# A change to a kernel

A Trainium2 kernel in Tile. Each change is traced through the code before it is run; then its result is given, and at the end why.

## The inputs

From the reference program:

~~~python
D_MODEL = 1024
BATCH = 1
SEQ = 1024
DEPTH = 1
GRID_W = 64
D_MIX = D_MODEL
D_CONV = D_MIX // 2
D_ATTN = D_MIX - D_CONV
HEAD_DIM = 64
N_HEADS = D_ATTN // HEAD_DIM
CONV_WIDTH = 31
NA_ROWS = 8
NA_COLS = 16
D_FF = -(-8 * D_MODEL // (3 * 256)) * 256
D_IN = 2 * D_CONV + 3 * D_ATTN
EPS = 1e-6
kernel_name = "hybrid_conformer_conv_neighbourhood_attn_block"
_drawn_inputs = setup_inputs
def setup_inputs(seed: int = 0) -> dict:
    key = jax.random.key(seed)
    ks = jax.random.split(key, 16)
    f32 = jnp.float32
    n = lambda k, shape, s: (jax.random.normal(k, shape, f32) * s).astype(f32)
    return {
        "x": n(ks[0], (BATCH, SEQ, D_MODEL), 1.0),
        "norm1_g": 1.0 + n(ks[1], (DEPTH, D_MODEL), 0.02),
        "w_in": n(ks[2], (DEPTH, D_MODEL, D_IN), D_MODEL ** -0.5),
        "q_norm_g": 1.0 + n(ks[3], (DEPTH, HEAD_DIM), 0.02),
        "k_norm_g": 1.0 + n(ks[4], (DEPTH, HEAD_DIM), 0.02),
        "rpb": n(ks[5], (DEPTH, N_HEADS, 2 * NA_ROWS - 1, 2 * NA_COLS - 1), 0.1),
        "dw_kernel": n(ks[6], (DEPTH, CONV_WIDTH, D_CONV), CONV_WIDTH ** -0.5),
        "dw_bias": n(ks[7], (DEPTH, D_CONV), 0.02),
        "conv_ln_g": 1.0 + n(ks[8], (DEPTH, D_CONV), 0.02),
        "conv_ln_b": n(ks[9], (DEPTH, D_CONV), 0.02),
        "w_out": n(ks[10], (DEPTH, D_MIX, D_MODEL), D_MIX ** -0.5),
        "norm2_g": 1.0 + n(ks[11], (DEPTH, D_MODEL), 0.02),
        "w_gate": n(ks[12], (DEPTH, D_MODEL, D_FF), D_MODEL ** -0.5),
        "w_up": n(ks[13], (DEPTH, D_MODEL, D_FF), D_MODEL ** -0.5),
        "w_down": n(ks[14], (DEPTH, D_FF, D_MODEL), D_FF ** -0.5),
    }
def setup_inputs(seed=0):
    import zlib
    import numpy as np
    out = dict(_drawn_inputs(seed))
    spreads = {}
    factors = {'norm1_g': 5.151,
     'q_norm_g': 8.0,
     'k_norm_g': 8.0,
     'rpb': 5.783,
     'dw_bias': 11.391,
     'conv_ln_g': 19.796,
     'conv_ln_b': 19.197,
     'norm2_g': 4.093}
    for name, (base, spread) in spreads.items():
        noise = np.random.default_rng([zlib.crc32(name.encode()), seed]).standard_normal(out[name].shape)
        drawn = base * np.exp(spread * noise) if base else spread * noise
        out[name] = __import__('jax').numpy.asarray(drawn.astype(out[name].dtype))
    for name, factor in factors.items():
        out[name] = (out[name] * factor).astype(out[name].dtype)
    return out
~~~

## The kernel

This version passes the check below. Parts that the changes do not touch are left out, as marked.

~~~python
import numpy as np
import concourse.bass as bass
import concourse.tile as tile
from concourse import bacc, bass_utils, mybir
F32 = mybir.dt.float32
F32R = mybir.dt.float32r
AF = mybir.ActivationFunctionType
OP = mybir.AluOpType
PSUM = bass.MemoryType.PSUM
P = 128
D = 1024
S = 1024
KB = D // P
DC = 512
NH = 8
HD = 64
CW = 31
FF = 2816
FB = FF // P
EPS = 1e-6
NEG = -1e30
GW = 64
AR = 12
SIDE = (16, 17, 18, 19, 20, 21, 22)
WIN = ((0, 24, 8), (8, 32, 0), (24, 32, 0), (40, 24, 0))
def layout(v):
    f = {k: np.asarray(a)[0] for k, a in v.items()}
    w_in = f["w_in"]
    ag = w_in[:, :2 * DC].reshape(KB, P, 8, P).transpose(2, 1, 0, 3)
    qkv = w_in[:, 2 * DC:].reshape(4, 2, P, 3, 512).transpose(3, 0, 2, 1, 4)
    gu = np.stack([f["w_gate"], f["w_up"]]).reshape(2, KB, P, FB, P).transpose(3, 0, 2, 1, 4)
    wd = f["w_down"].reshape(FB, P, D)
    par = np.concatenate([
        f["norm1_g"].reshape(KB, P).T,
        f["dw_kernel"].reshape(CW, 4, P).transpose(2, 1, 0).reshape(P, 4 * CW),
        f["dw_bias"].reshape(4, P).T,
        f["conv_ln_g"].reshape(4, P).T,
        f["conv_ln_b"].reshape(4, P).T,
        np.concatenate([f["q_norm_g"]] * 2)[:, None],
        np.concatenate([f["k_norm_g"]] * 2)[:, None],
        f["norm2_g"].reshape(KB, P).T,
    ], axis=1)
    xt = f["x"].T.reshape(4, 2, P, 2, 512).transpose(3, 0, 2, 1, 4)
    out = {
        "x": f["x"],
        "xp": f["x"].reshape(2, 8, 4, 16, D).transpose(4, 0, 2, 3, 1).reshape(KB, P, S),
        "xt": xt,
        "xa": np.concatenate([xt[0, 0, :, 0, :256], f["norm1_g"][:2 * P].reshape(2, P).T], axis=1),
        "ag": ag.reshape(8, P, KB * P),
        "qkv": qkv.reshape(3, 4, P, 1024),
        "wo": f["w_out"],
        "gu": gu.reshape(FB, 2, P, KB * P),
        "wd": wd,
        "rpb": f["rpb"],
        "par": par,
    }
    return {k: np.ascontiguousarray(a) for k, a in out.items()}
def body(tc, a):
    from contextlib import ExitStack
    with ExitStack() as ctx:
        build(ctx, tc, a)
def build(ctx, tc, a):
    nc = tc.nc
    pe, act, dve, pool = nc.tensor, nc.scalar, nc.vector, nc.gpsimd
    sb = ctx.enter_context(tc.tile_pool(name="sb", bufs=1))
    ps = ctx.enter_context(tc.tile_pool(name="ps", bufs=1, space=PSUM))
    ctx.enter_context(tc.manual_schedule())
    dr = ctx.enter_context(tc.tile_pool(name="dr", bufs=1, space=bass.MemoryType.DRAM))
    def T(tag, shape, bufs, name, dt=F32):
        return sb.tile(shape, dt, tag=tag, bufs=bufs, name=name)
    def G(name, dt=F32):
        return T("G", [P, 1024], 21, name, dt)
    def R(name):
        return T("R", [P, 1024], 4, name)
    def H(name, dt=F32):
        return T("H", [P, 4096], 7, name, dt)
    def ST(name, dt=F32):
        return T("st", [P, 512], 5, name, dt)
    def SM(name, n=8):
        return T("sm", [P, 8], 12, name)[:, :n]
    def mm(name):
        return ps.tile([P, 512], F32, tag="mm", bufs=4, name=name)
    def tp(name):
        return ps.tile([P, 512], F32, tag="tp", bufs=2, name=name)
    def cv(name):
        return ps.tile([P, 1024], F32, tag="cv", bufs=1, name=name)
    def split(hi, lo, src, sub=(pool,)):
        act.copy(hi, src)
        n = src.shape[-1] // len(sub)
        for i, eng in enumerate(sub):
            sl = slice(i * n, (i + 1) * n)
            eng.tensor_tensor(*[w[..., sl] for w in (lo, src, hi.bitcast(F32))], OP.subtract)
    def mac(acc, l, r, start, stop):
        (lh, ll), (rh, rl) = l, r
        pe.matmul(acc, lh, rh, start=start, stop=False, skip_group_check=True)
        pe.matmul(acc, lh, rl, start=False, stop=False, skip_group_check=True)
        pe.matmul(acc, ll, rh, start=False, stop=stop, skip_group_check=True)
    def lr(w):
        return w[:, :512], w[:, 512:]
    woven = []
    def weave():
        if woven:
            woven.pop(0)()
    def unravel():
        while woven:
            weave()
    chunks, raws = [], {}
    pos = [0, 0]
    def want(src, name, dst, sub=(pool,)):
        chunks.append((src, name, dst, sub))
    def issue():
        if pos[0] < len(chunks):
            src, name, _, _ = chunks[pos[0]]
            if pos[0] not in raws:
                raws[pos[0]] = R(name + "r")
            d = raws[pos[0]]
            if len(src.shape) == 3:
                d = d.rearrange("p (k m) -> p k m", k=src.shape[1])
            sl = slice(512 if name == "wk0" else 0, None)
            nc.sync.dma_start(d[:, sl], src[:, sl])
            pos[0] += 1
    def take(n=1, ahead=True):
        for _ in range(n):
            i = pos[1]
            while pos[0] <= i:
                issue()
            _, _, dst, sub = chunks[i]
            hi, lo = dst()
            split(hi, lo, raws.pop(i), sub)
            pos[1] += 1
            if ahead and pos[0] < i + 4:
                issue()
    def take_parts(jobs, n=4, sub=pool):
        i = pos[1]
        hi, lo = chunks[i][2]()
        w = 1024 // n
        def part(o):
            sl = slice(o, o + w)
            split(hi[:, sl], lo[:, sl], raws[i][:, sl], (sub,))
            if o + w == 1024:
                raws.pop(i)
                issue()
        pos[1] += 1
        jobs.extend(lambda o=o: part(o) for o in range(0, 1024, w))
    def g_pair(name, into):
        def dst():
            hl = (G(name + "h", F32R), G(name + "l", F32R))
            into.append(hl)
            return hl
        return dst
    def quad(name, into):
        held, n = [], [0]
        def dst():
            if not held:
                held.append(H(name, F32R))
            o = n[0] * 2048
            n[0] += 1
            hl = (held[0][:, o:o + 1024], held[0][:, o + 1024:o + 2048])
            into.append(hl)
            return hl
        return dst
# ... lines 162 to 164 left out
    for k2 in range(4):
        want(a["qkv"][1, k2], f"wk{k2}", wkq if k2 < 2 else g_pair(f"wk{k2}", wn[1]), (dve, pool))
    for c in range(4):
        for i in (1, 0):
# ... lines 169 to 173 left out
    def wo_dst(d, k0):
        def dst():
            if (d, k0 // 4) == (1, 1):
                if not woq:
                    woq.append(H(f"wo{d}{k0}", F32R))
                o = k0 % 4 * 1024
                hl = (woq[0][:, o:o + 1024], woq[0][:, o + 1024:o + 2048])
            else:
                hl = (G(f"wo{d}{k0}h", F32R), G(f"wo{d}{k0}l", F32R))
            for j in range(2):
                wo[d, k0 + j] = [w[:, j * 512:(j + 1) * 512] for w in hl]
            return hl
        return dst
    for d in range(2):
        for k0 in (4, 6, 0, 2):
            want(a["wo"][k0 * P:(k0 + 2) * P, d * 512:(d + 1) * 512].rearrange("(k p) m -> p k m", p=P),
                 f"wo{d}{k0}", wo_dst(d, k0), (pool,) * 4 if d == 0 and k0 < 4 else (dve,) if d == 1 else (pool,))
    hT = [[H(f"hT{h}{w}", F32R).rearrange("p (k s) -> p k s", s=512) for w in range(2)] for h in range(2)]
    x_t, xr = {}, {}
    FIRST, SECOND, ALL = slice(0, 256), slice(256, 512), slice(0, 512)
    def load_x(t):
        x_t[t] = G(f"x{t}")
        nc.sync.dma_start(x_t[t], a["x"][t * P:(t + 1) * P, :])
    def load_xt(h, kp, sl):
        if (h, kp) not in xr:
            xr[h, kp] = G(f"xt{h}{kp}").rearrange("p (k s) -> p k s", s=512)
        ks = slice(1, 2) if (h, kp, sl) == (0, 0, FIRST) else slice(0, 2)
        nc.sync.dma_start(xr[h, kp][:, ks, sl], a["xt"][h, kp][:, ks, sl])
    xr[0, 0] = G("xt00").rearrange("p (k s) -> p k s", s=512)
    raws[0] = R("wk0r")
    ones = ST("ones")[:, :P]
    ident = T("ident", [P, P], 1, "ident")
    par = T("par", [P, 154], 1, "par")
    one = T("one", [P, 1], 1, "one")
    xa = ST("xa")[:, :258]
    nc.sync.dma_start(xa, a["xa"])
    nc.scalar.dma_start(raws[0][:, :512], chunks[0][0][:, :512])
    nc.scalar.dma_start(par, a["par"])
    for kp in range(4):
        load_xt(0, kp, FIRST)
        if kp < 3:
            issue()
        load_xt(0, kp, SECOND)
    g1 = par[:, 0:8]
    dwk = par[:, 8:132].rearrange("p (c t) -> p c t", t=CW)
    dwb, lng, lnb = par[:, 132:136], par[:, 136:140], par[:, 140:144]
    qg, kg, g2 = par[:, 144:145], par[:, 145:146], par[:, 146:154]
    eps = T("eps", [P, 1], 1, "eps")
    dve.memset(eps, EPS)
    dve.memset(one, 1.0)
    warm = SM("warm", 1)
    act.activation(warm, eps, AF.Sqrt)
    pool.memset(ones, 1.0)
    run_up = tp("up")
    for _ in range(9):
        pe.matmul(run_up[:, :P], ones, ones, start=True, stop=True)
    pool.affine_select(ident, ones, pattern=[[-1, P]], compare_op=OP.is_equal, fill=0.0,
                       base=0, channel_multiplier=1)
    qgs = T("qgs", [P, 1], 1, "qgs")
    t1 = [dr.tile([NH, 16, 15, ncol], F32, name=f"t1{ty}") for ty, ncol in enumerate((24, 32, 24))]
    tf = {(rh, ty): dr.tile([16, 8, NH, AR * t1[ty].shape[-1]], F32, name=f"tf{rh}{ty}")
          for rh in range(2) for ty in range(3)}
    def rstd_of(ss, scale, name):
        n = ss.shape[-1]
        sd = SM(name + "d", n)
        act.activation(sd, ss, AF.Sqrt, bias=eps, scale=scale)
        r = SM(name + "r", n)
        dve.reciprocal(r, sd)
        return r
    r1 = T("r1", [P, 8], 1, "r1")
    def h_split(h, k, sl):
        src, g = xr[h, k // 2][:, k % 2, sl], g1[:, k:k + 1]
        if (h, sl) == (0, FIRST) and k < 2:
            g = xa[:, 256 + k:257 + k]
            if k == 0:
                src = xa[:, :256]
        hi, lo = [w[:, k, sl] for w in hT[h]]
        act.activation(hi, src, AF.Copy, scale=g)
        dve.scalar_tensor_tensor(lo, src, g, hi.bitcast(F32), OP.mult, OP.subtract)
    def bn_sum(t, ss=None):
        st, mv = T("bn", [P, 2, 6], 2, f"sb{t}"), SM(f"sv{t}", 2)
        ss = SM(f"s1{t}", 1) if ss is None else ss
        for i in range(2):
            dve.bn_stats(st[:, i], x_t[t][:, i * 512:(i + 1) * 512])
        dve.bn_aggr(mv, st)
        dve.scalar_tensor_tensor(ss, mv[:, 0:1], mv[:, 0:1], mv[:, 1:2], OP.mult, OP.add)
        return ss, 1.0
    def sq_sum(t, ss=None):
        ss = SM(f"s1{t}", 1) if ss is None else ss
        act.activation(cv(f"j{t}"), x_t[t], AF.Square, accum_out=ss)
        return ss, 1.0 / D
    def stats1(t):
        root1(t, *(bn_sum if t % 2 else sq_sum)(t))
    def root1(t, ss, scale):
        n = ss.shape[-1]
        sd = SM(f"sd1{t}", n)
        act.activation(sd, ss, AF.Sqrt, bias=eps, scale=scale)
        dve.reciprocal(r1[:, t:t + n], sd)
    rb = []
    def r_rows(h):
        if not rb:
            rb.append(G("rb"))
        pt = tp(f"rb{h}")
        for i in range(4):
            pe.transpose(pt[:, i * P:(i + 1) * P], r1[:, 4 * h + i:4 * h + i + 1].to_broadcast([P, P]), ident)
        dve.tensor_copy(rb[0][:, h * 512:(h + 1) * 512], pt)
    def nat(n, t, bank=mm):
        z = bank(f"z{n}{t}")
        h, o = divmod(t * P, 512)
        for k in range(KB):
            mac(z, [q[:, k, o:o + P] for q in hT[h]],
                [q[:, (k % 2) * 512:(k % 2) * 512 + 512] for q in wn[n][k // 2]], k == 0, k == KB - 1)
            weave()
        return z
    u = []
    def span(t):
        lo, hi = max(0, 15 - t), min(S, S + 15 - t)
        return slice(lo, hi), slice(lo + t - 15, hi + t - 15)
    def conv_taps():
        for c in range(4):
            while len(u) <= c or not u[c][1]:
                yield False
            uc = u[c][0]
            acc = cv(f"cv{c}")
            dve.tensor_scalar(acc, uc, dwk[:, c, 15:16], dwb[:, c:c + 1], op0=OP.mult, op1=OP.add)
            yield True
            for t in range(CW):
                if t != 15 and t not in SIDE:
                    o, i = span(t)
                    dve.scalar_tensor_tensor(acc[:, o], uc[:, i], dwk[:, c, t:t + 1], acc[:, o], OP.mult, OP.add)
                    yield True
            for _ in range(2 * len(SIDE)):
                if len(aside) <= c or not aside[c][1]:
                    side()
            dve.tensor_tensor(uc, acc, aside[c][0], OP.add)
            yield True
    aside = []
    def side_taps():
        for c in range(4):
            while len(u) <= c or not u[c][1]:
                yield
            uc = u[c][0]
            pa = G(f"pa{c}")
            aside.append([pa, False])
            for n, t in enumerate(SIDE):
                o, i = span(t)
                if n == 0:
                    pool.memset(pa[:, S - 1:], 0.0)
                    act.activation(pa[:, o], uc[:, i], AF.Copy, scale=dwk[:, c, t:t + 1])
                else:
                    pr = G(f"pr{c}{t}")
                    act.activation(pr[:, o], uc[:, i], AF.Copy, scale=dwk[:, c, t:t + 1])
                    pool.tensor_tensor(pa[:, o], pa[:, o], pr[:, o], OP.add)
                aside[c][1] = n == len(SIDE) - 1
                yield
    sides = side_taps()
    def side():
        next(sides, None)
    conv = conv_taps()
    def pump(n):
        for _ in range(n):
            if not next(conv, False):
                return
    qT, kT = H("qT").rearrange("p (c s) -> p c s", s=S), H("kT").rearrange("p (c s) -> p c s", s=S)
    def head_sq(n, t, z):
        sq, ss = ST(f"sq{n}{t}"), SM(f"s{n}{t}")
        r = r1[:, t:t + 1]
        if n == 1 and t < 4:
            act.activation(sq, z, AF.Square, scale=r)
            dve.tensor_reduce(ss, sq.rearrange("p (h d) -> p h d", d=HD), mybir.AxisListType.X, OP.add)
        else:
            for h in range(NH):
                act.activation(sq[:, h * HD:(h + 1) * HD], z[:, h * HD:(h + 1) * HD], AF.Square, scale=r,
                               accum_out=ss[:, h:h + 1])
        sd = SM(f"d{n}{t}")
        act.activation(sd, ss, AF.Sqrt, bias=eps, scale=1.0 / HD)
        return sd
    def head_scale(n, t, z, sd):
        r = SM(f"r{n}{t}")
        dve.reciprocal(r, sd)
        zn = ST(f"zn{n}{t}")
        dve.scalar_tensor_tensor(zn.rearrange("p (h d) -> p h d", d=HD), z.rearrange("p (h d) -> p h d", d=HD),
                                 r1[:, t:t + 1], r[:, :, None].to_broadcast([P, NH, HD]), OP.mult, OP.mult)
        return zn
    def head_T(n, t, zn):
        pt = tp(f"zt{n}{t}")
        for c in range(4):
            pe.transpose(pt[:, c * P:(c + 1) * P], zn[:, c * P:(c + 1) * P], ident)
        if n == 0:
            q5 = qT.rearrange("p c (h b j i) -> p c h b j i", h=2, b=4, j=16)
            p5 = pt.rearrange("p (c i b j) -> p c i b j", c=4, i=2, j=16)
            for i in range(2):
                act.activation(q5[:, :, t // 4, :, :, 2 * (t % 4) + i], p5[:, :, i], AF.Copy, scale=qgs)
        else:
            act.activation(kT[:, :, t * P:(t + 1) * P], pt.rearrange("p (c s) -> p c s", s=P), AF.Copy, scale=kg)
    vd = dr.tile([S, 512], F32, name="vd")
    def value_out(t, z):
        vs = ST(f"vs{t}")
        act.activation(vs, z, AF.Copy, scale=r1[:, t:t + 1])
        nc.scalar.dma_start(vd[t * P:(t + 1) * P, :], vs)
    pend = []
    def step(post=None, n_taps=4):
        todo = pend[:]
        pend.clear()
        if post is not None:
            pend.append(post)
        behind()
        for f in todo:
            f(n_taps)
        if not todo:
            pump(n_taps)
        side()
    def head_post(n, t, z, lag=7):
        def f(n_taps):
            sd = head_sq(n, t, z)
            pump(2 + {(1, 5): 3, (0, 1): 2}.get((n, t), 0))
            zn = head_scale(n, t, z, sd)
            pump(1)
            woven.extend([lambda: None] * lag)
            woven.append(lambda: head_T(n, t, zn))
        return f
    def glu_step(c, h, part, accs, extra=None):
        acc = accs[part] = mm(f"gl{c}{h}{part}")
        w = [q.rearrange("p (k m) -> p k m", m=P) for q in wag[1 - part, c][0]]
        for k in range(KB):
            mac(acc, [q[:, k, :] for q in w], [q[:, k, :] for q in hT[h]], k == 0, k == KB - 1)
            weave()
        if extra:
            extra(0)
        def gate(n_taps):
            sg = accs["sg"] = ST(f"sg{c}{h}")
            row = rb[0][:, h * 512:(h + 1) * 512]
            dve.tensor_tensor(sg, acc, row, OP.mult)
            act.activation(sg, sg, AF.Sigmoid)
            pump(2 if (c, h) == (1, 0) else 1)
            dve.tensor_tensor(sg, sg, row, OP.mult)
            pump(n_taps - 2)
        def val(n_taps):
            if h == 0:
                u.append([G(f"u{c}"), False])
            dve.tensor_tensor(u[c][0][:, h * 512:(h + 1) * 512], acc, accs["sg"], OP.mult)
            u[c][1] = h == 1
            pump(3)
        step((gate, val)[part])
    aside_dma = []
    def bias_tables():
        neg = G("neg")
        pool.memset(neg, NEG)
        def fill1(ty):
            n = 15 * t1[ty].shape[-1]
            nc.sync.dma_start(t1[ty].rearrange("h j u b -> (h j) (u b)"), neg[:, :n])
        def fill2(rh, ty):
            n = 3 * AR * t1[ty].shape[-1] if ty != 1 else 2 * AR * 32
            for o in range(0, NH * AR * t1[ty].shape[-1], n):
                w = min(n, NH * AR * t1[ty].shape[-1] - o)
                nc.sync.dma_start(tf[rh, ty].rearrange("j i h c -> (j i) (h c)")[:, o:o + w], neg[:, :w])
        def run(ty, j):
            b0, shift = ((max(j - 8, 0), 15), (j, 7), (min(j, 8), 7))[ty]
            o = b0 - j + shift
            nc.sync.dma_start(t1[ty][:, j, :, b0:b0 + 16], a["rpb"][:, :, o:o + 16])
        def rows_of(rh, ty, i):
            ncol = t1[ty].shape[-1]
            a0 = max(i - 4, 0) if rh == 0 else min(i, 4)
            u0 = a0 - i + (7 if rh == 0 else 3)
            nc.sync.dma_start(tf[rh, ty][:, i, :, a0 * ncol:(a0 + 8) * ncol],
                              t1[ty][:, :, u0:u0 + 8, :].rearrange("h j u b -> j h (u b)"))
        for ty in (0, 2, 1):
            fill1(ty)
        for ty in (0, 2, 1):
            aside_dma.extend(lambda ty=ty, j=j: run(ty, j) for j in range(16))
            for rh in range(2):
                aside_dma.append(lambda rh=rh, ty=ty: fill2(rh, ty))
        for ty in (0, 2, 1):
            for rh in range(2):
                aside_dma.extend(lambda rh=rh, ty=ty, i=i: rows_of(rh, ty, i) for i in range(8))
    def behind(n=6):
        for _ in range(n):
            if aside_dma:
                aside_dma.pop(0)()
    def project(n, t, post):
        z = nat(n, t)
        step(post(n, t, z))
    zs = [mm(f"z1{t}") for t in range(4)]
    def four(kp, js, ts):
        for j, t in ((j, t) for j in js for t in ts):
            k = 2 * kp + j
            mac(zs[t], [q[:, k, t * P:(t + 1) * P] for q in hT[0]],
                [q[:, j * 512:(j + 1) * 512] for q in wn[1][kp]], k == 0, k == KB - 1)
    def first_two(j):
        for part in range(2):
            for t in range(2):
                hi, lo = [q[:, j, t * P:(t + 1) * P] for q in hT[0]]
                wh, wl = [q[:, j * 512:(j + 1) * 512] for q in wn[1][0]]
                if part == 0:
                    pe.matmul(zs[t], hi, wh, start=j == 0, stop=False, skip_group_check=True)
                    pe.matmul(zs[t], lo, wh, start=False, stop=False, skip_group_check=True)
                else:
                    pe.matmul(zs[t], hi, wl, start=False, stop=False, skip_group_check=True)
    for kp in range(4):
        parts = []
        take_parts(parts, 2, dve)
        for j in range(2):
            h_split(0, 2 * kp + j, FIRST)
            parts[j]()
        for j in range(2):
            h_split(0, 2 * kp + j, SECOND)
# ... lines 480 to 485 left out
        if kp < 3:
            if kp > 0:
                four(kp, (0, 1), (0, 1))
            four(kp, (0, 1), (2, 3))
    dve.tensor_scalar(qgs, qg, HD ** -0.5, None, op0=OP.mult)
    take(1, False)
    ss = SM("s123", 2)
# ... lines 493 to 510 left out
    glu_step(0, 0, 0, accs)
    for k in range(4, KB):
        h_split(1, k, ALL)
    ss = SM("s14", 4)
    for t in range(4, 8):
        bn_sum(t, ss[:, t - 4:t - 3])
    act.activation(ss, ss, AF.Sqrt, bias=eps)
    dve.reciprocal(r1[:, 4:], ss)
    glu_step(0, 0, 1, accs)
    accs = {}
    glu_step(0, 1, 0, accs)
    glu_step(0, 1, 1, accs, lambda _: r_rows(1))
    for t in range(4, 8):
        project(1, t, head_post)
        if t in (4, 6):
            take()
        if t == 4:
            bias_tables()
    for c in range(1, 4):
        for h in range(2):
            accs = {}
            for part in range(2):
                glu_step(c, h, part, accs)
                if c < 3 and part == 0 or c == 3 and (h, part) != (1, 1):
                    take(2 if c == 3 and h == part == 0 else 1)
    for t in range(8):
        project(0, t, head_post)
        if t % 2 == 0:
            take()
    def table(rh, ty):
        n = AR * t1[ty].shape[-1]
        src = tf[rh, ty].rearrange("j i h c -> (j i) (h c)")
        if rh == 0 and ty == 0:
            parts = [(G(f"tab{k}")[:, :n * min(3, NH - 3 * k)], 3 * k) for k in range(3)]
        else:
            parts = [(H(f"tab{rh}{ty}")[:, :NH * n], 0)]
        heads = []
        for w, h0 in parts:
            nc.sync.dma_start(w, src[:, h0 * n:h0 * n + w.shape[-1]])
            heads += [w[:, o:o + n] for o in range(0, w.shape[-1], n)]
        return heads
    vwt, vw = {}, {}
    def load_vw(cb, *gs):
        c0, ncol, _ = WIN[cb]
        if gs[0] % 2 == 0:
            vwt[cb, gs[0] // 2] = G(f"vw{cb}{gs[0]}").rearrange("p (g d) -> p g d", d=512)
        w = vwt[cb, gs[0] // 2]
        for r in range(4):
            nc.sync.dma_start(w[r * ncol:(r + 1) * ncol, gs[0] % 2:gs[-1] % 2 + 1, :],
                              vd.rearrange("(g r c) d -> r c g d", r=4, c=GW)[r, c0:c0 + ncol, gs[0]:gs[-1] + 1, :])
        for g in gs:
            vw[cb, g] = w[:4 * ncol, g % 2, :]
    k4 = kT.rearrange("p c (r w) -> p c r w", w=GW)
    order = [(rh, cb) for cb in (0, 3, 1, 2) for rh in range(2)]
    tab, et, es, pTs, os_, sums, pp, mx, cvs = {}, {}, {}, {}, {}, {}, {}, {}, {}
    at = []
    def score_mm(i):
        s_, hp = divmod(i, 4)
        rh, cb = order[s_]
        t = rh * 4 + cb
        c0, ncol, _ = WIN[cb]
        s2 = cv(f"s{i}") if i > 0 and i % 2 == 0 else None
        out = []
        for hh in range(2):
            s = (mm(f"s{i}{hh}") if s2 is None else lr(s2)[hh])[:, :AR * ncol]
            pe.matmul(s, qT[hh * HD:(hh + 1) * HD, hp, t * P:(t + 1) * P],
                      k4[hh * HD:(hh + 1) * HD, hp, rh * 4:rh * 4 + AR, c0:c0 + ncol], start=True, stop=True)
            out.append(s)
        return out
    def score_max(i, hh, s):
        s_, hp = divmod(i, 4)
        rh, cb = order[s_]
        if i not in es:
            et[i] = G(f"e{i}").rearrange("p (h n) -> p h n", h=2)
            es[i] = et[i][:, :, :AR * WIN[cb][1]]
            sums[i] = SM(f"rs{i}", 2)
        mx[i, hh] = SM(f"mx{i}{hh}", 1)
        dve.tensor_tensor_reduce(out=es[i][:, hh], in0=s[hh], in1=tab[rh, cb][2 * hp + hh], scale=-1.0,
                                 scalar=3.0e38, op0=OP.add, op1=OP.min, accum_out=mx[i, hh])
    def score_exp(i, hh):
        e = es[i][:, hh]
        act.activation(e, e, AF.Exp, bias=mx.pop((i, hh)), scale=-1.0, accum_out=sums[i][:, hh:hh + 1])
    def both(i, s):
        for hh in range(2):
            score_max(i, hh, s)
            score_exp(i, hh)
    def score_norm(i):
        rs = sums.pop(i)
        dve.reciprocal(rs, rs)
        for hh in range(2):
            pool.tensor_scalar(es[i][:, hh], es[i][:, hh], rs[:, hh:hh + 1], 1.0, op0=OP.mult, op1=OP.mult)
    def flip(i):
        s_, hp = divmod(i, 4)
        m = 4 * WIN[order[s_][1]][1]
        if i % 2 == 0:
            cvs[i] = cv(f"p{i}")
        pp[i] = lr(cvs[i]) if i % 2 == 0 else [mm(f"p{i}{hh}") for hh in range(2)]
        for hh, pt in enumerate(pp[i]):
            for g in range(3):
                pe.transpose(pt[:m, g * P:(g + 1) * P], es[i][:, hh, g * m:(g + 1) * m], ident)
    def flip_out(i, hh=None):
        m = 4 * WIN[order[i // 4][1]][1]
        w = et[i][:m, :, :384]
        pTs[i] = [w[:, h].rearrange("p (n q) -> p n q", q=P) for h in range(2)]
        if hh is None:
            dve.tensor_copy(w, cvs[i].rearrange("p (h n) -> p h n", h=2)[:m, :, :384])
        else:
            act.copy(w[:, hh], pp[i][hh][:m, :384])
    def weigh(i):
        s_, hp = divmod(i, 4)
        rh, cb = order[s_]
        if hp == 0:
            os_[s_] = tp(f"o{s_}").rearrange("p (c q) -> p c q", c=4)
        for g in range(3):
            for hh in range(2):
                c = (2 * hp + hh) * HD
                pe.matmul(os_[s_][hh * HD:(hh + 1) * HD, hp], vw[cb, rh + g][:, c:c + HD], pTs[i][hh][:, g],
                          start=g == 0, stop=g == 2)
    def half(name):
        w = H(name, F32R).rearrange("p (w k s) -> p w k s", w=2, s=512)
        return w[:, 0], w[:, 1]
    def at_of(s_):
        rh, cb = order[s_]
        return [w[:, :, cb * P:cb * P + P] for w in at[rh]]
    def evac_hi(s_):
        if not at:
            at.extend(half(f"at{h}") for h in range(2))
        act.copy(at_of(s_)[0], os_[s_])
    def evac_lo(s_):
        hi, lo = at_of(s_)
        dve.tensor_tensor(lo, os_[s_], hi.bitcast(F32), OP.subtract)
    def value(t):
        z = nat(2, t, mm if t < 6 else tp)
        step(lambda n_taps: (value_out(t, z), pump(n_taps)))
    jobs = []
    def load_window(cb):
        load_vw(cb, 0, 1)
        load_vw(cb, 2, 3)
    for t in range(6):
        value(t)
        if t == 2:
            while aside_dma:
                behind()
            tab[0, 0] = table(0, 0)
        if t == 3:
            tab[1, 0] = table(1, 0)
            tab[0, 3] = table(0, 2)
    act.activation(warm, eps, AF.Exp)
    s0 = score_mm(0)
    both(0, s0)
    pump(200)
    value(6)
    load_vw(0, 0, 1)
    load_vw(0, 2)
    s1, s3 = score_mm(1), score_mm(3)
    step()
    score_norm(0)
    both(1, s1)
    both(3, s3)
    score_norm(1)
    def second():
        both(2, score_mm(2))
        score_norm(2)
    woven.extend([second] + [lambda: None] * 3 + [lambda: flip(0)])
    value(7)
    flip_out(0)
    step()
    load_vw(0, 3)
    load_window(3)
    tab[1, 3] = table(1, 2)
    xd = dr.tile([KB, P, S], F32, name="xd")
    cm, xT, acc = [], {}, {}
    OUTER, INNER = "outer", "inner"
    def cols(w, sel):
        if sel == OUTER:
            return w.rearrange("p (b q) -> p b q", b=4)[:, 0:4:3]
        return w[:, P:3 * P] if sel == INNER else w
    def proj(m, h, ks, sel=None, every=1):
        out = cols(acc[m, h], sel)
        for n, k in enumerate(ks):
            r = [cols(w[:, k % 4], sel) for w in (cm if k < 4 else at)[h]]
            mac(out, [w[:, m % 4 * P:m % 4 * P + P] for w in wo[m // 4, k]], r, k == 4 and sel != INNER, k == 3)
            if n % every == every - 1:
                weave()
    def conv_T(t):
        y = cv(f"y{t}")[:, :512] if t in (0, 3) else tp(f"y{t}")
        for c in range(4):
            pe.transpose(y[:, c * P:(c + 1) * P], u[c][0][:, t * P:(t + 1) * P], ident)
        return y
    cs = {}
    def conv_stats(t, y):
        st6, mv, sd = SM(f"bs{t}", 6), SM(f"bm{t}", 2), SM(f"bd{t}", 1)
        dve.bn_stats(st6, y)
        dve.bn_aggr(mv, st6)
        act.activation(sd, mv[:, 1:2], AF.Sqrt, bias=eps)
        cs[t] = y, mv, sd
        if 1 <= t <= 4:
            conv_scale(t - 1)
        if t >= 4:
            conv_scale(t)
# ... lines 711 to 723 left out
    def conv_silu(h, c):
        y = tp(f"z{h}{c}")
        for i in range(4):
            pe.transpose(y[:, i * P:(i + 1) * P], xh[4 * h + i][:, c * P:(c + 1) * P], ident)
        act.activation(y, y, AF.Silu, bias=lnb[:, c:c + 1], scale=lng[:, c:c + 1])
        hi, lo = [w[:, c].rearrange("p (b j i) -> p b j i", b=4, j=16) for w in cm[h]]
        split(hi, lo, y.rearrange("p (i b j) -> p b j i", b=4, j=16), (dve,))
    xh = []
    def load_xT(m):
        xT[m] = G(f"xT{m}")
        nc.sync.dma_start(xT[m], a["xp"][m])
    def resid(m, h):
        w = xT[m][:, h * 512:(h + 1) * 512]
        dve.tensor_tensor(w, acc[m, h], w, OP.add)
        nc.sync.dma_start(xd[m][:, h * 512:(h + 1) * 512], w)
    def fill(m, *ks):
        if not acc:
            act.activation(warm, eps, AF.Sqrt)
        if (m, 0) not in acc:
            acc[m, 0] = mm(f"pj{m}0")
        proj(m, 0, ks, OUTER)
    for i in range(4, 32, 2):
        if i == 4:
            tab[0, 1] = tab[0, 2] = table(0, 1)
        if i == 8:
            tab[1, 1] = tab[1, 2] = table(1, 1)
        if i in (8, 12):
            load_window(i // 6)
# ... lines 752 to 801 left out
    ATTN, CONV = (4, 5, 6, 7), (0, 1, 2, 3)
# ... lines 803 to 805 left out
    take()
    while pos[0] < min(len(chunks), pos[1] + 4):
        issue()
    for m in range(2, 4):
        acc[m, 0] = mm(f"pj{m}0")
        proj(m, 0, ATTN)
    cc = cv("pj01")
# ... lines 813 to 834 left out
    ssum, rn, rows = {}, {}, {}
    def square(m, h, eng=pool):
        sq = ST(f"sq2{m}{h}")
        act.activation(sq, xT[m][:, h * 512:(h + 1) * 512], AF.Square)
        if h not in ssum:
            ssum[h] = sq
        else:
            eng.tensor_tensor(ssum[h], ssum[h], sq, OP.add)
    def token_sums(h):
        pt = tp(f"ss{h}")
        for t in range(4):
            pe.matmul(pt[:, t:t + 1], ssum[h][:, t * P:(t + 1) * P], one, start=True, stop=True)
        sd, rn[h] = SM(f"r2{h}d", 4), SM(f"r2{h}r", 4)
        act.activation(sd, pt[:, :4], AF.Sqrt, bias=eps, scale=1.0 / D)
        dve.reciprocal(rn[h], sd)
    def token_rows(h):
        rows[h] = tp(f"rw{h}")
        for t in range(4):
            pe.transpose(rows[h][:, t * P:(t + 1) * P], rn[h][:, t:t + 1].to_broadcast([P, P]), ident)
    def norm2(k, h):
        w = xT[k][:, h * 512:(h + 1) * 512]
        dve.scalar_tensor_tensor(w, w, g2[:, k:k + 1], rows[h], OP.mult, OP.mult)
    HK, QF = KB // 2, FB // 2
    raw_gu, top, tsum = {}, {}, {}
    def load_gu(i, j):
        if i < FB:
            raw_gu[i, j] = R(f"gu{i}{j}")
            nc.sync.dma_start(raw_gu[i, j], a["gu"][ms[i], j])
    tqs = {}
    def tq_slot(name, q, dt=F32):
        if name not in tqs:
            tqs[name] = H(name, dt)
        return tqs[name][:, q * 1024:(q + 1) * 1024]
    def t_sums(i, ns):
        (b11, b21), (b12, b22) = lr(raw_gu[i, 0]), lr(raw_gu[i, 1])
        for n in ns:
            if n in (1, 3):
                if i > 1:
                    tsum[i, n // 2] = G(f"ts{i}{n}")
                else:
                    tsum[i, n // 2] = tq_slot("tqa", 2 * i + n // 2)
            o = lr(tsum[i, (n - 1) // 2])[(n - 1) % 2]
            l, r = ((b12, b11), (b22, lr(tsum[i, 0])[0]), (b22, b12), (b21, lr(tsum[i, 0])[1]))[n - 1]
            dve.tensor_tensor(o, l, r, OP.subtract)
    ORDER = ("m1", "m6", "m7", "m2", "m5", "m4", "m3")
# ... lines 880 to 882 left out
    PARTS = {"m1": {-7: ("P1", "P6"), -5: ("P2", "P5", "P7"), -3: ("P3", "P4")},
             "m2": {-1: ("P1", "P6"), 0: ("P2", "P5", "P7"), 2: ("P3", "P4")}}
    FIRST_I = {"m1": 4, "m2": 6}
    parted = lambda i, p: i >= FIRST_I.get(p, FB)
    products += [(i, p) for i in range(2, FB) for p in ORDER if not parted(i, p) and (i > 3 or p not in ("m1", "m2"))]
    starts = {i: products.index((i, "m6")) for i in range(2, FB, 2)}
    parts_at = {}
# ... lines 890 to 893 left out
    LEAD = {"load": 2, "P1": -2, "P6": -2, "P7": -2, "P4": -1}
    EARLY = [(i, p) for i0, ps_ in ((0, ("m1", "m2", "m7", "m4", "m6", "m5")), (2, ("m1", "m2")), (0, ("m3",))) for p in ps_
             for i in (i0, i0 + 1)]
    tasks = [(EARLY.index(ip) if ip in EARLY else n, ip) for n, ip in enumerate(products)]
    for n, gs in parts_at.items():
        for m, i, g in gs:
            tasks += [(n - LEAD[q] - 0.5, (m, i, q)) for q in (("load",) if "P1" in g else ()) + g if q in LEAD]
    tasks.sort(key=lambda w: w[0])
    quad, raw4, sum4 = {}, {}, {}
    def prep_part(m, i, p):
        j, o = (m, i), 512 * (m == "m2")
        if p == "load":
            raw4[j] = G(f"qr{i}{m}")
            for b in range(2):
                nc.sync.dma_start(raw4[j][:, b * 512:(b + 1) * 512], a["gu"][ms[i + b], 0][:, o:o + 512])
            return
        w = raw4[j]
        w11, w12, w21, w22 = [w[:, o:o + 256] for o in range(0, 1024, 256)]
        if p == "P1":
            quad[j, 0] = lr(G(f"qa{i}{m}", F32R))
            split(*quad[j, 0], w[:, :512], (pool,))
        elif p == "P6":
            sum4[j] = G(f"qs{i}{m}")
            s1, s2, s3, s4 = [sum4[j][:, o:o + 256] for o in range(0, 1024, 256)]
            for o, l, r, op in ((s1, w21, w22, OP.add), (s2, s1, w11, OP.subtract),
                                (s3, w11, w21, OP.subtract), (s4, w12, s2, OP.subtract)):
                dve.tensor_tensor(o, l, r, op)
            quad[j, 1] = lr(G(f"qb{i}{m}", F32R))
            split(*quad[j, 1], sum4[j][:, :512], (pool,))
        elif p == "P7":
            quad[j, 2] = lr(G(f"qc{i}{m}", F32R))
            split(*quad[j, 2], sum4[j][:, 512:], (pool,))
        else:
            t = ST(f"qd{i}{m}", F32R)
            quad[j, 3] = t[:, :256], t[:, 256:]
            split(*quad[j, 3], w22, (pool,))
    tok_raw, tok4, tmp4, pair_sl = {}, {}, {}, [None]
    TOK_AT = {1: (0, 0), 2: (1, 1), 3: (0, 1), 4: (1, 0)}
    def quarter_of(m, q):
        k, c = divmod(q, 2)
        k = 2 * k + HK * (m == "m2")
        return [w[:, k:k + 2, c * 256:c * 256 + 256] for w in h2]
    def tok_sum(m, n):
        g, c = TOK_AT[n]
        if (m, g) not in tok_raw:
            tok_raw[m, g] = G(f"qt{m}{g}").rearrange("p (c k s) -> p c k s", c=2, s=256)
        for k in range(2):
            x11, x12, x21, x22 = [xT[2 * q + k + HK * (m == "m2")][:, e:e + 256] for q in range(2) for e in (0, 256)]
            s1, s2 = [tok_raw[m, TOK_AT[w][0]][:, TOK_AT[w][1], k] if (m, TOK_AT[w][0]) in tok_raw else None for w in (1, 2)]
            l, r = {1: (x12, x11), 3: (x22, x12), 2: (x22, s1), 4: (x21, s2)}[n]
            dve.tensor_tensor(tok_raw[m, g][:, c, k], l, r, OP.subtract)
    def tok_split(m, n):
        g, c = TOK_AT[n]
        if n == 4:
            tok4[m, n] = quarter_of(m, 1)
        else:
            t = G(f"qT{n}{m}", F32R).rearrange("p (w k s) -> p w k s", w=2, s=256)
            tok4[m, n] = [t[:, 0], t[:, 1]]
        split(*tok4[m, n], tok_raw[m, g][:, c], (pool,))
    TOK = {17: [(tok_split, "m1", 2)], 18: [(tok_split, "m1", 1)], 19: [(tok_split, "m1", 3)], 21: [(tok_split, "m1", 4)],
# ... lines 954 to 976 left out
        to = gt if m == "m1" else sl
# ... lines 978 to 1013 left out
    def block(r, k):
        return xT[k % HK + HK * (r[1] == "2")][:, 512 * (r[0] == "2"):512 * (r[0] == "2") + 512]
    def left(n, k, what, sub=dve):
# ... lines 1017 to 1029 left out
        if what == "sub":
            sub.tensor_tensor(lo, block(o, k), hi.bitcast(F32), OP.subtract)
    def lefts(n, sub=(dve,) * 4, first=None, upto=HK):
        for k in range(HK + 1):
            if k < HK:
                first(k) if first else left(n, k, "sum")
            if 0 < k <= upto:
                left(n, k - 1, "split", sub[k - 1])
    def h2_one(k):
        norm2(k, 0)
        split(h2[0][:, k], h2[1][:, k], xT[k][:, :512])
# ... lines 1041 to 1066 left out
    sd = dr.tile([QF, P, 7 * 512], F32, name="sd")
    LEFT = {"m1": "A11", "m2": "A12", "m3": "S4", "m4": "A22", "m5": "S1", "m6": "S2", "m7": "S3"}
# ... lines 1069 to 1072 left out
        first = p in ("m1", "m6", "m7") or alone
# ... lines 1074 to 1085 left out
    def gate2(i, acc):
        dve.tensor_tensor(acc, acc, u2[i], OP.add)
        act.activation(acc, acc, AF.Silu)
    def up2(i, r, acc):
        dve.tensor_tensor(r, acc, r, OP.mult)
        keep(i, 1, r)
# ... lines 1092 to 1130 left out
            def f(n):
                o, x, y, op = ((s1, g21, g22, OP.add), (s2, s1, g11, OP.subtract),
                               (s3, g11, g21, OP.subtract), (s4, g12, s2, OP.subtract))[n]
                dve.tensor_tensor(o, x, y, op)
                if n in (1, 3):
                    nc.sync.dma_start(sd[k][:, n // 2 * 1024:n // 2 * 1024 + 1024], q[n // 2])
            extra.extend(lambda n=n: f(n) for n in range(4))
    seen, extra = set(), []
    SEQ = ("m1", "m2", "m6", "m5", "m7", "m3", "m4")
    COL = {"m1": 4, "m2": 5, "m6": 1, "m5": 0, "m7": 2, "m3": 3, "m4": 6}
    items = [(p, k) for p in SEQ for k in range(QF)]
    wd, sraw, blk, t2, ops, om = {}, {}, {}, {}, {}, {}
    def load_wd(k, h):
        if k not in wd:
            if k < 18:
                wd[k] = G(f"wd{k}")
            else:
                if k == 18:
                    om["wd"] = H("wdh")
                wd[k] = om["wd"][:, (k - 18) * 1024:(k - 17) * 1024]
        nc.sync.dma_start(wd[k][:, h * 512:(h + 1) * 512], a["wd"][k, :, h * 512:(h + 1) * 512])
# ... lines 1152 to 1166 left out
    def t2_at(k):
        if 0 not in t2:
            t2[0] = H("t2")
        return (t2[0] if k < 8 else om["m1"])[:, k % 8 * 512:k % 8 * 512 + 512]
# ... lines 1171 to 1194 left out
    def prep_items(n):
        for _ in range(n):
            prep_item(n_prep[0])
            n_prep[0] += 1
    after = {1: lambda: (act.activation(warm, eps, AF.Silu), [norm2(k, 1) for k in range(HK)], lefts("S3", upto=2)),
             3: lambda: [left("S3", k, "split") for k in (2, 3)],
             4: lambda: lefts("A22", first=lambda k: norm2(k + HK, 1)),
             5: lambda: lefts("S2"),
             6: lambda: [left("S1", k, "sum cast") for k in range(HK)],
             7: lambda: left("S1", 0, "sub"),
# ... lines 1205 to 1242 left out
    GA = [mm(f"A{t}d") for t in range(4)]
    GB = [tp("B0d"), tp("B1d"), *lr(cv("B2d"))]
    res = {}
    def load_res(p, t):
        tok, d = {"m2": (0, 0), "m3": (0, 1), "m4": (1, 0), "m7": (1, 1)}[p]
        res[p, t] = ST(f"res{p}{t}")
        nc.sync.dma_start(res[p, t], xd[4 * d + t][:, tok * 512:(tok + 1) * 512])
    def store(p, t, w, queue=None, o=0):
        tok, d = {"m2": (0, 0), "m3": (0, 1), "m4": (1, 0), "m7": (1, 1)}[p]
        o += tok * 512
        (queue or (nc.scalar if p == "m4" else nc.sync)).dma_start(a["out"][4 * d + t][:, o:o + w.shape[-1]], w)
    def quarter(w, o, t):
        return w[:, o + t * 512:o + t * 512 + 512]
# ... lines 1256 to 1275 left out
    def add_res(p, t):
        w = {"m7": quarter(om["u"], 2048, t), "m3": quarter(om["m1"], 2048, t), "m4": quarter(om["u"], 0, t)}[p]
        pool.tensor_tensor(w, w, res[p, t], OP.add)
    def down(n, t):
        p, k = items[n]
        acc, q = (GA if p in ("m1", "m2", "m7", "m4") else GB)[t], ops[n]
        mac(acc, [q[:, 2 + h, t * P:(t + 1) * P] for h in range(2)], [q[:, h] for h in range(2)],
            k == 0 and p in ("m1", "m6", "m7"), k == QF - 1)
# ... lines 1284 to 1316 left out
def kernel(**inputs):
# ... lines 1318 to 1320 left out
    for k, v in arrays.items():
        ins[f"in_{k}"] = v
        aps[k] = nc.dram_tensor(f"in_{k}", v.shape, mybir.dt.from_np(v.dtype), kind="ExternalInput").ap()
    aps["out"] = nc.dram_tensor("out_0_dram", (KB, P, S), F32, kind="ExternalOutput").ap()
# ... lines 1325 to 1330 left out
~~~

## The check

Each version is built for the chip and then run in the instruction-level simulator with its race detector on. The run must end, and the outputs must be finite and agree with the reference within bounds. A version can fail by a data race, a semaphore race, a deadlock, NaN or inf, wrong values, a read of memory that it has not written, or a refusal by the build. The simulator fills memory that was never written with NaN and refuses most reads of bytes that still belong to an earlier tile. Tile gives a tile its slot at its first write; tiles of one tag take their slots in the order in which the code first writes them, while other ready work may be reordered; a deadlock over slots is found when the kernel is built.

## Change 1, to the kernel above

~~~diff
--- before.py
+++ after.py
@@ -20,9 +20,10 @@
 EPS = 1e-6
 NEG = -1e30
 GW = 64
-AR = 12
+AR = (11, 12)
 SIDE = (16, 17, 18, 19, 20, 21, 22)
-WIN = ((0, 24, 8), (8, 32, 0), (24, 32, 0), (40, 24, 0))
+WIN = ((0, 23), (8, 31), (24, 31), (40, 24))
+NCOL = (23, 31, 24)
 def layout(v):
     f = {k: np.asarray(a)[0] for k, a in v.items()}
     w_in = f["w_in"]
@@ -230,8 +231,8 @@
     pool.affine_select(ident, ones, pattern=[[-1, P]], compare_op=OP.is_equal, fill=0.0,
                        base=0, channel_multiplier=1)
     qgs = T("qgs", [P, 1], 1, "qgs")
-    t1 = [dr.tile([NH, 16, 15, ncol], F32, name=f"t1{ty}") for ty, ncol in enumerate((24, 32, 24))]
-    tf = {(rh, ty): dr.tile([16, 8, NH, AR * t1[ty].shape[-1]], F32, name=f"tf{rh}{ty}")
+    t1 = [dr.tile([NH, 16, 15, ncol], F32, name=f"t1{ty}") for ty, ncol in enumerate(NCOL)]
+    tf = {(rh, ty): dr.tile([16, 8, NH, AR[rh] * NCOL[ty]], F32, name=f"tf{rh}{ty}")
           for rh in range(2) for ty in range(3)}
     def rstd_of(ss, scale, name):
         n = ss.shape[-1]
@@ -420,19 +421,19 @@
         neg = G("neg")
         pool.memset(neg, NEG)
         def fill1(ty):
-            n = 15 * t1[ty].shape[-1]
+            n = 15 * NCOL[ty]
             nc.sync.dma_start(t1[ty].rearrange("h j u b -> (h j) (u b)"), neg[:, :n])
         def fill2(rh, ty):
-            n = 3 * AR * t1[ty].shape[-1] if ty != 1 else 2 * AR * 32
-            for o in range(0, NH * AR * t1[ty].shape[-1], n):
-                w = min(n, NH * AR * t1[ty].shape[-1] - o)
+            n = (3 if ty != 1 else 2) * AR[rh] * NCOL[ty]
+            for o in range(0, NH * AR[rh] * NCOL[ty], n):
+                w = min(n, NH * AR[rh] * NCOL[ty] - o)
                 nc.sync.dma_start(tf[rh, ty].rearrange("j i h c -> (j i) (h c)")[:, o:o + w], neg[:, :w])
         def run(ty, j):
             b0, shift = ((max(j - 8, 0), 15), (j, 7), (min(j, 8), 7))[ty]
             o = b0 - j + shift
             nc.sync.dma_start(t1[ty][:, j, :, b0:b0 + 16], a["rpb"][:, :, o:o + 16])
         def rows_of(rh, ty, i):
-            ncol = t1[ty].shape[-1]
+            ncol = NCOL[ty]
             a0 = max(i - 4, 0) if rh == 0 else min(i, 4)
             u0 = a0 - i + (7 if rh == 0 else 3)
             nc.sync.dma_start(tf[rh, ty][:, i, :, a0 * ncol:(a0 + 8) * ncol],
@@ -538,10 +539,10 @@
         if t % 2 == 0:
             take()
     def table(rh, ty):
-        n = AR * t1[ty].shape[-1]
+        n = AR[rh] * NCOL[ty]
         src = tf[rh, ty].rearrange("j i h c -> (j i) (h c)")
         if rh == 0 and ty == 0:
-            parts = [(G(f"tab{k}")[:, :n * min(3, NH - 3 * k)], 3 * k) for k in range(3)]
+            parts = [(G(f"tab{k}")[:, :4 * n], 4 * k) for k in range(2)]
         else:
             parts = [(H(f"tab{rh}{ty}")[:, :NH * n], 0)]
         heads = []
@@ -551,8 +552,8 @@
         return heads
     vwt, vw = {}, {}
     def load_vw(cb, *gs):
-        c0, ncol, _ = WIN[cb]
-        if gs[0] % 2 == 0:
+        c0, ncol = WIN[cb]
+        if (cb, gs[0] // 2) not in vwt:
             vwt[cb, gs[0] // 2] = G(f"vw{cb}{gs[0]}").rearrange("p (g d) -> p g d", d=512)
         w = vwt[cb, gs[0] // 2]
         for r in range(4):
@@ -560,21 +561,36 @@
                               vd.rearrange("(g r c) d -> r c g d", r=4, c=GW)[r, c0:c0 + ncol, gs[0]:gs[-1] + 1, :])
         for g in gs:
             vw[cb, g] = w[:4 * ncol, g % 2, :]
+    def load_first():
+        c0, ncol = WIN[0]
+        w = vwt["first"] = G("vwf").rearrange("p (g d) -> p g d", d=512)
+        for r in range(AR[0]):
+            for g in range(2):
+                a0, a1 = max(r * ncol, g * P), min((r + 1) * ncol, g * P + P)
+                if a0 < a1:
+                    t = r * GW + c0 + a0 - r * ncol
+                    nc.sync.dma_start(w[a0 - g * P:a1 - g * P, g, :], vd[t:t + a1 - a0, :])
     k4 = kT.rearrange("p c (r w) -> p c r w", w=GW)
     order = [(rh, cb) for cb in (0, 3, 1, 2) for rh in range(2)]
     tab, et, es, pTs, os_, sums, pp, mx, cvs = {}, {}, {}, {}, {}, {}, {}, {}, {}
     at = []
+    def width(s_):
+        rh, cb = order[s_]
+        return AR[rh] * WIN[cb][1]
+    def groups(s_):
+        n, m = width(s_), P if s_ == 0 else 4 * WIN[order[s_][1]][1]
+        return [slice(o, min(o + m, n)) for o in range(0, n, m)]
     def score_mm(i):
         s_, hp = divmod(i, 4)
         rh, cb = order[s_]
         t = rh * 4 + cb
-        c0, ncol, _ = WIN[cb]
+        c0, ncol = WIN[cb]
         s2 = cv(f"s{i}") if i > 0 and i % 2 == 0 else None
         out = []
         for hh in range(2):
-            s = (mm(f"s{i}{hh}") if s2 is None else lr(s2)[hh])[:, :AR * ncol]
+            s = (mm(f"s{i}{hh}") if s2 is None else lr(s2)[hh])[:, :width(s_)]
             pe.matmul(s, qT[hh * HD:(hh + 1) * HD, hp, t * P:(t + 1) * P],
-                      k4[hh * HD:(hh + 1) * HD, hp, rh * 4:rh * 4 + AR, c0:c0 + ncol], start=True, stop=True)
+                      k4[hh * HD:(hh + 1) * HD, hp, rh * 4:rh * 4 + AR[rh], c0:c0 + ncol], start=True, stop=True)
             out.append(s)
         return out
     def score_max(i, hh, s):
@@ -582,7 +598,10 @@
         rh, cb = order[s_]
         if i not in es:
             et[i] = G(f"e{i}").rearrange("p (h n) -> p h n", h=2)
-            es[i] = et[i][:, :, :AR * WIN[cb][1]]
+            n, gs = width(s_), groups(s_)
+            es[i] = et[i][:, :, :n]
+            if n < len(gs) * gs[0].stop:
+                pool.memset(et[i][:, :, n:len(gs) * gs[0].stop], 0.0)
             sums[i] = SM(f"rs{i}", 2)
         mx[i, hh] = SM(f"mx{i}{hh}", 1)
         dve.tensor_tensor_reduce(out=es[i][:, hh], in0=s[hh], in1=tab[rh, cb][2 * hp + hh], scale=-1.0,
@@ -600,32 +619,36 @@
         for hh in range(2):
             pool.tensor_scalar(es[i][:, hh], es[i][:, hh], rs[:, hh:hh + 1], 1.0, op0=OP.mult, op1=OP.mult)
     def flip(i):
-        s_, hp = divmod(i, 4)
-        m = 4 * WIN[order[s_][1]][1]
         if i % 2 == 0:
             cvs[i] = cv(f"p{i}")
         pp[i] = lr(cvs[i]) if i % 2 == 0 else [mm(f"p{i}{hh}") for hh in range(2)]
         for hh, pt in enumerate(pp[i]):
-            for g in range(3):
-                pe.transpose(pt[:m, g * P:(g + 1) * P], es[i][:, hh, g * m:(g + 1) * m], ident)
+            gs = groups(i // 4)
+            m = gs[0].stop
+            for g, k in enumerate(gs):
+                pe.transpose(pt[:m, g * P:(g + 1) * P], et[i][:, hh, k.start:k.start + m], ident)
     def flip_out(i, hh=None):
-        m = 4 * WIN[order[i // 4][1]][1]
-        w = et[i][:m, :, :384]
+        gs = groups(i // 4)
+        m, n = gs[0].stop, len(gs) * P
+        w = et[i][:m, :, :n]
         pTs[i] = [w[:, h].rearrange("p (n q) -> p n q", q=P) for h in range(2)]
         if hh is None:
-            dve.tensor_copy(w, cvs[i].rearrange("p (h n) -> p h n", h=2)[:m, :, :384])
+            dve.tensor_copy(w, cvs[i].rearrange("p (h n) -> p h n", h=2)[:m, :, :n])
         else:
-            act.copy(w[:, hh], pp[i][hh][:m, :384])
+            act.copy(w[:, hh], pp[i][hh][:m, :n])
     def weigh(i):
         s_, hp = divmod(i, 4)
         rh, cb = order[s_]
         if hp == 0:
             os_[s_] = tp(f"o{s_}").rearrange("p (c q) -> p c q", c=4)
-        for g in range(3):
+        gs = groups(s_)
+        for g, k in enumerate(gs):
+            n = k.stop - k.start
+            v = vwt["first"][:, g, :] if s_ == 0 else vw[cb, rh + g]
             for hh in range(2):
                 c = (2 * hp + hh) * HD
-                pe.matmul(os_[s_][hh * HD:(hh + 1) * HD, hp], vw[cb, rh + g][:, c:c + HD], pTs[i][hh][:, g],
-                          start=g == 0, stop=g == 2)
+                pe.matmul(os_[s_][hh * HD:(hh + 1) * HD, hp], v[:n, c:c + HD], pTs[i][hh][:n, g],
+                          start=g == 0, stop=g == len(gs) - 1)
     def half(name):
         w = H(name, F32R).rearrange("p (w k s) -> p w k s", w=2, s=512)
         return w[:, 0], w[:, 1]
@@ -660,7 +683,8 @@
     both(0, s0)
     pump(200)
     value(6)
-    load_vw(0, 0, 1)
+    load_first()
+    load_vw(0, 1)
     load_vw(0, 2)
     s1, s3 = score_mm(1), score_mm(3)
     step()
~~~

### Trace

1. Hunks in order.
 - Constants: `AR = (11, 12)` per row half, `WIN` loses its third field, widths become 23, 31, 31, 24, and `NCOL = (23, 31, 24)`.
 - DRAM `t1`, `tf`: shapes shrink.
 - `fill1`, `fill2`, `rows_of`: new lengths.
 - `table`: two G tiles instead of three for (0, 0).
 - `load_vw`: allocates when the key is absent.
 - `load_first`: new G tile `vwf`, filled from `vd`.
 - `width`, `groups`: new index helpers.
 - `score_mm`, `score_max`: new widths and a Pool memset of a tail in the `e` tile.
 - `flip`, `flip_out`, `weigh`: loops over groups on cv, mm and tp banks.
 - Start-up calls: `load_first()`, `load_vw(0, 1)`, `load_vw(0, 2)`.

2. Are the smaller windows still wide enough? Query columns 0..15 start their 16-wide windows at 0..7, last column 22, so 23 columns. Columns 16..31 start at 8..23, last 38, so 31 from 8. Columns 32..47 reach 54, so 31 from 24. Columns 48..63 cover 40..63, so 24. Rows 0..7 start at 0..3 and end at 10, so 11 rows. Rows 8..15 cover 4..15, so 12. No attended key is dropped.

3. Bias builders. `run` writes `b0:b0 + 16`: ty 0 has b0 up to 7 (end 23), ty 1 up to 15 (end 31), ty 2 up to 8 (end 24), each equal to its NCOL. `rows_of` has a0 up to 3 for rh 0 (end row 11) and up to 4 for rh 1 (end row 12). `fill1` takes 345, 465 and 360 columns of `neg`. `fill2` takes at most 864 for ty 2, 828 for ty 0 and 744 for ty 1, all below 1024. Its `min` handles the remainder: for (0, 0), n=759 and total 2024 give 759, 759, 506. Every masked element is filled before the `run` or `rows_of` copies into its table, in the same DMA order with Tile's dependencies.

4. `table(0, 0)`: n=253, each part is 4n=1012 columns of a 1024 tile, from offsets 0 and 1012, total 2024. The inner range yields four heads per part, eight in all, so `tab[rh, cb][2 * hp + hh]` is indexed correctly to 7. The largest H table is 8*372=2976 of 4096.

5. Groups by hand.
 - s_=0: width 253, m=128, slices 0:128 and 128:253, padded to 256.
 - s_=1: 276, m=92, three full groups, no padding.
 - s_=2: 264, m=96, last slice 192:264, padded to 288.
 - s_=4: 341, m=124, last 248:341, padded to 372.
 - s_=5: 372, full.
 
 All widths fit the 512-column half or bank.

6. Does `flip` read an unwritten tail? It reads `et[i][:, hh, k.start:k.start + m]`. For s_=0 the last read is 128:256. DVE and ScalarE write only 0:253; `pool.memset(et[i][:, :, n:len(gs) * gs[0].stop], 0.0)` writes 253:256 for both heads. For s_=2 it writes 264:288, for s_=4 341:372. Pool writes SBUF here, never PSUM, so the engine is legal. The memset precedes the transpose in program order and Tile adds the cross-engine wait. The maximum, exponent sum and normalisation use `es` of width n, so zeros enter no sum.

7. `flip_out`: for s_=0 n=256 and `(n q)` with q=128 gives two groups; PSUM columns 0:256 on 128 partitions were all written by transposes. For the others n=384 on m partitions, equally covered. The copy overwrites `et` after the transposes have read it, an overlap Tile orders.

8. Does `vwf` hold the keys in packed order? Key r*23+c must lie at partition (r*23+c) mod 128 of group (r*23+c)//128. At r=0, a0=0 and a1=23 copy tokens 0..22 to partitions 0..22. At r=5, span 115..138: g=0 gets 115..127 from tokens 320..332; g=1 gets partitions 0..9 from t=320+128-115=333. At r=10, span 230..253 goes to partitions 102..124 from tokens 640..662. Group 1 is written to 125 partitions, exactly the `v[:n]` with n=125 that `weigh` reads. Source and destination are both [a1-a0, 512].

9. Are the last `vd` tokens issued as writes before the load? Row 10 needs tokens 640..662, from `value_out(5)`. `value(6)` calls `step`, which runs the pending post of tile 5 before `load_first()`. The read therefore follows the write in program order, and Tile waits on the DMA completion. The Trainium skill's DMA page says two DMAs on one engine or queue are not ordered, so that semaphore wait is what closes this; it comes from the tracked DRAM tile.

10. `load_vw(0, 1)`: key (0, 0) is absent, so a tile is made and slice `1:2` is written for group 1. Only `vw[0, 1]` is set; s_=0 uses `vwt["first"]`, and s_=1 reads `vw[cb, rh + g]` with 1, 2, 3. Group 2 makes key (0, 1), and the later `load_vw(0, 3)` reuses it because the key exists. `load_window(3)` makes (3, 0) and (3, 1). No lookup of `vw[0, 0]` remains in the printed lines.

11. `weigh` with short last groups: s_=2 g=2 uses 72 partitions = 3 rows of 24, matching `w[r * ncol...]`; s_=4 uses 93 = 3*31. Start is on g=0, stop on the last of 2 or 3 groups. Operands start at partition 0 with at most 128 rows, and output halves start at 0 and 64, all legal. The score matmul is fp32 with a moving view 11 by 23, giving 253 columns, equal to its output.

12. Slots of G (21). The old start-up used three tab tiles plus two vw; the new one uses two tab, `vwf` and two vw. At the first write of `e1`, both have u 4, e 2 and five of these: 11, apart from the weights. At `e3`, tab0 is already read for heads 2 and 3: u 4, tab 1, vw 3, e 3 = 11. At `e2`, tab1 is still needed: u 4, tab 1, vw 3, e 4 = 12, against 11 before, since old tab2 was free by then. The printed takes (4 parts, 1, 2, 8, 4) plus a left-out one reach the value weights, at most four pairs = 8 tiles. 12+8=20, below 21. Is a `wo` chunk also live? The chunk count suggests not, though that order is partly left out.

13. After `value(7)` the value weights are released: u 4, `vwf`, four vw, four e = 13, leaving 8 until `weigh(3)` frees `vwf`. The loop body is left out, so its takes before `weigh(3)` cannot be counted. The surplus is one tile for a short stretch; once `vwf` is gone the population is the old one. A deadlock is possible but nothing printed leads to it.

14. Does the early memset create a cycle on Pool? It sits where the tile was first written anyway, just ahead of the DVE operation. For `e1` it follows `score_norm(0)` in Pool's queue, whose inputs come from earlier ScalarE and DVE work. No Pool wait points to a later instruction.

15. Forecast: no certain fault is found. The riskiest new access is the second group of `vwf` read by `weigh`, closed by the `a0 < a1` splits covering partitions 0..124 and by `v[:n, c:c + HD]`. The padding reads are closed by the memset. The remaining doubt is the single extra G tile before `weigh(3)`. A pass is the expected result.

Verdict before the run: it passes the check (chance of passing: 84 in 100).

### Result

The version passed the check. It also gave the right result on a Trainium2 chip.

## Why change 1 passed

A near version read memory that it had not written, or went out of bounds:

~~~text
RuntimeError: Attempt to read data for psum tensor p0_2172 (id: 74) accessed memory that's potentially conflicting with
  - cv3_1845 (line 87, 
~~~

From that version to this one:

~~~diff
--- before.py
+++ after.py
@@ -599,5 +599,8 @@
         if i not in es:
             et[i] = G(f"e{i}").rearrange("p (h n) -> p h n", h=2)
-            es[i] = et[i][:, :, :width(s_)]
+            n, gs = width(s_), groups(s_)
+            es[i] = et[i][:, :, :n]
+            if n < len(gs) * gs[0].stop:
+                pool.memset(et[i][:, :, n:len(gs) * gs[0].stop], 0.0)
             sums[i] = SM(f"rs{i}", 2)
         mx[i, hh] = SM(f"mx{i}{hh}", 1)
@@ -621,6 +624,8 @@
         pp[i] = lr(cvs[i]) if i % 2 == 0 else [mm(f"p{i}{hh}") for hh in range(2)]
         for hh, pt in enumerate(pp[i]):
-            for g, k in enumerate(groups(i // 4)):
-                pe.transpose(pt[:k.stop - k.start, g * P:(g + 1) * P], es[i][:, hh, k], ident)
+            gs = groups(i // 4)
+            m = gs[0].stop
+            for g, k in enumerate(gs):
+                pe.transpose(pt[:m, g * P:(g + 1) * P], et[i][:, hh, k.start:k.start + m], ident)
     def flip_out(i, hh=None):
         gs = groups(i // 4)
~~~

The fragile place is the short last group. For slot 0, `groups` gives 0:128 and 128:253, so the second group has 125 keys. `flip_out` still copies `[:m, :, :n]` with m = 128 and n = 256 from the `cv` tile.

In the near version the transpose wrote `pt[:k.stop - k.start, ...]`, only 125 partitions of columns 128:256. Partitions 125 to 127 of those columns kept bytes of earlier tiles of the same tag. The message names psum tensor `p0` and `cv3`; that the reader is the `tensor_copy` of `flip_out(0)` is likely, since the message prints no instruction.

Here each transpose takes `et[i][:, hh, k.start:k.start + m]` and writes `pt[:m, ...]`, so all 128 partitions are written. That makes it read columns 253:256 of `et`, which neither the scores nor the exponentials write. `pool.memset(et[i][:, :, n:len(gs) * gs[0].stop], 0.0)` writes them first. Slots of width 264 and 341 are padded to 288 and 372 the same way.

The values were never at stake: `weigh` reads only `pTs[i][hh][:n, g]` against `v[:n, ...]`. The deciding rule, refusal of bytes that belong to an earlier tile, comes from the stated check and the message.

The trace in hindsight. The forecast was right. Steps 6 and 7 decided it: step 6 shows the padding is written before the transpose, step 7 that the copied PSUM region is fully written, which is exactly what the near version lacked.



Step 12 rested partly on a guess about left-out chunks ("The chunk count suggests not"), and step 13 could not count the takes in the left-out loop. The pass settles both for this version: the extra `vwf` slot causes no deadlock. It also settles the DMA ordering in step 9 and the Pool queue in step 14 for the simulator; the reported chip run gave the right result as well.

To carry over. When a tiled dimension gets a short last group, compare the partitions each transpose writes with the region the later copy reads. If the transpose is widened to match, check who writes the padding it now reads.
